# A change to a kernel

A Trainium2 kernel in raw Bass for eight cores. Each change is traced through the code before it is run; then its result is given, and at the end why.

## The inputs

From the reference program:

~~~python
D_MODEL = 1024
BATCH = 8
SEQ = 4096
DEPTH = 4
POOL_WIDTH = D_MODEL // 2
POOL_WINDOWS = (2, 4, 8, 16)
N_POOL_GROUPS = 4
POOL_GROUP = POOL_WIDTH // N_POOL_GROUPS
POOL_MAX_WINDOW = 16
CONV_WIDTH = D_MODEL // 2
CONV_KERNEL = 31
LRU_WIDTH = D_MODEL
LRU_HEADS = 4
LRU_BLOCK = LRU_WIDTH // LRU_HEADS
LRU_CONV = 4
LRU_C = 8.0
N_BRANCHES = 3
IN_WIDTH = 2 * POOL_WIDTH + 3 * CONV_WIDTH + 2 * LRU_WIDTH + N_BRANCHES * D_MODEL
EPS = 1e-6
kernel_name = "hybrid_pool_conv_rglru_gated_trunk"
def setup_inputs(seed: int = 0) -> dict:
    key = jax.random.key(seed)
    ks = jax.random.split(key, 24)
    f32 = jnp.float32
    def nrm(k, shape, fan_in):
        return jax.random.normal(k, shape, f32) * (fan_in ** -0.5)
    def small(k, shape, s=0.01):
        return jax.random.normal(k, shape, f32) * s
    a0 = jax.random.uniform(ks[17], (DEPTH, LRU_WIDTH), f32, 0.9, 0.999)
    sig = a0 ** (1.0 / LRU_C)
    lru_lambda = jnp.log(sig) - jnp.log1p(-sig)
    return {
        "x": jax.random.normal(ks[0], (BATCH, SEQ, D_MODEL), f32),
        "norm_pre": 1.0 + small(ks[1], (DEPTH, D_MODEL), 0.05),
        "w_in": nrm(ks[2], (DEPTH, D_MODEL, IN_WIDTH), D_MODEL),
        "pool_w": nrm(ks[3], (DEPTH, N_POOL_GROUPS, POOL_GROUP, POOL_GROUP), POOL_GROUP),
        "pool_scale": 1.0 + small(ks[4], (DEPTH, POOL_WIDTH), 0.05),
        "w_pool_out": nrm(ks[5], (DEPTH, POOL_WIDTH, D_MODEL), POOL_WIDTH),
        "conv_dw": nrm(ks[6], (DEPTH, CONV_KERNEL, CONV_WIDTH), CONV_KERNEL),
        "conv_b": small(ks[7], (DEPTH, CONV_WIDTH)),
        "conv_ln_g": 1.0 + small(ks[8], (DEPTH, CONV_WIDTH), 0.05),
        "conv_ln_b": small(ks[9], (DEPTH, CONV_WIDTH)),
        "w_conv_out": nrm(ks[10], (DEPTH, CONV_WIDTH, D_MODEL), CONV_WIDTH),
        "lru_conv_w": nrm(ks[11], (DEPTH, LRU_CONV, LRU_WIDTH), LRU_CONV),
        "lru_conv_b": small(ks[12], (DEPTH, LRU_WIDTH)),
        "lru_wa": nrm(ks[13], (DEPTH, LRU_HEADS, LRU_BLOCK, LRU_BLOCK), LRU_BLOCK),
        "lru_ba": small(ks[14], (DEPTH, LRU_WIDTH)),
        "lru_wx": nrm(ks[15], (DEPTH, LRU_HEADS, LRU_BLOCK, LRU_BLOCK), LRU_BLOCK),
        "lru_bx": small(ks[16], (DEPTH, LRU_WIDTH)),
        "lru_lambda": lru_lambda,
        "w_lru_out": nrm(ks[18], (DEPTH, LRU_WIDTH, D_MODEL), LRU_WIDTH),
        "w_out": nrm(ks[19], (DEPTH, D_MODEL, D_MODEL), D_MODEL),
        "norm_post": 1.0 + small(ks[20], (DEPTH, D_MODEL), 0.05),
    }
~~~

## The kernel

This version passes the check below. Parts that the changes do not touch are left out, as marked.

~~~python
import numpy as np
import concourse.bass as bass
import concourse.mybir as mybir
from concourse.bass_utils import run_bass_kernel_spmd
F32 = mybir.dt.float32
F32R = mybir.dt.float32r
BF16 = mybir.dt.bfloat16
AF = mybir.ActivationFunctionType
ALU = mybir.AluOpType
D = 1024
SEQ = 4096
DEPTH = 4
T = 512
NKT = 8
INW = 7680
EPS = 1e-6
NVL = 132
NCONST = 1952
NPH = 4
NG = 16
NSH = 9
HIST = 8
CH = 4096
RING = 5
NSQ = 5
NBF = 6
NCF = 2
NPK = 23
PK_USED = [CH] * 15 + [512, CH, CH, CH, CH, CH, CH, CH]
NSC = 27
SC_USED = PK_USED + [CH] * 4
SETS = {AF.Silu: (1,), AF.Tanh: (1, 2), AF.Exp: (3, 2), AF.Ln: (3,)}
class Op:
    __slots__ = ("eng", "fn", "deps", "order", "sig", "val", "dma_key", "uid", "cost", "lat", "table",
                 "succ", "left", "ready", "due")
    def __init__(self, eng, fn, dma_key=None, uid=0, cost=0.3, lat=0.0, table=()):
        self.eng = eng
        self.fn = fn
# ... lines 39 to 44 left out
        self.cost = cost
# ... lines 46 to 51 left out
class Prog:
    ENGS = ("pe", "act", "dve", "pool", "sp")
    def __init__(self):
        self.all = []
        self.ops = {e: [] for e in self.ENGS}
        self.bufs = {}
        self.n = 0
        self.dma_cnt = {}
    def _dep(self, op, prod, raw):
        if prod is op:
            return
        op.order.append(prod)
        if prod.dma_key is None and prod.eng == op.eng:
            if op.eng == "pe":
                return
        prod.sig = True
        if prod not in op.deps:
            op.deps.append(prod)
    def add(self, eng, fn, reads=(), writes=(), dma_key=None, cost=0.3, lat=0.0, table=()):
        self.n += 1
        op = Op(eng, fn, dma_key, self.n, cost, lat, table)
        for k in reads:
            b = self.bufs.setdefault(k, {"w": [], "r": []})
            for w in b["w"]:
                self._dep(op, w, True)
        for k in writes:
            b = self.bufs.setdefault(k, {"w": [], "r": []})
            for w in b["w"]:
                self._dep(op, w, False)
            for r in b["r"]:
                self._dep(op, r, False)
        for k in reads:
            self.bufs[k]["r"].append(op)
        for k in writes:
            b = self.bufs[k]
            b["w"] = [op]
            b["r"] = []
        self.all.append(op)
        return op
    def arrange(self):
# ... lines 92 to 107 left out
        wait = {e: [] for e in self.ENGS}
# ... lines 109 to 115 left out
        while done < len(self.all):
            best, at = None, 1e18
            for e in self.ENGS:
                if wait[e]:
                    x = max(free[e], min(o.ready for o in wait[e]))
                    if x < at:
                        best, at = e, x
# ... lines 123 to 148 left out
    def emit(self, nc, sems, final_waits):
# ... lines 150 to 159 left out
        def run(ename):
            def body(eng):
                waited = {}
                for op in self.ops[ename]:
                    need = {}
                    for d in op.deps:
                        key = d.dma_key if d.dma_key is not None else d.eng
                        need[key] = max(need.get(key, 0), d.val)
                    for key, val in need.items():
                        if waited.get(key, 0) >= val:
                            continue
                        eng.wait_ge(sems[key], val)
                        waited[key] = val
                    ins = op.fn(eng)
                    if op.dma_key is not None:
                        ins.then_inc(sems[op.dma_key], 16)
                    elif op.sig:
                        ins.then_inc(sems[ename], 1)
                if ename == "sp":
                    for key in final_waits:
                        if key in self.dma_cnt:
                            eng.wait_ge(sems[key], self.dma_cnt[key])
            return body
        with nc.Block() as block:
# ... lines 184 to 186 left out
def build_nc(n_tiles=SEQ // T, depth=DEPTH, debug=False):
    ntok = n_tiles * T
    nc = bass.Bass("TRN2", target_bir_lowering=False, dynamic_dma_scratch_size=1024)
    xT = nc.dram_tensor("xT", [NKT, 128, ntok], F32, kind="ExternalInput").ap()
    wpk = nc.dram_tensor("wpk", [depth, NPK, 128, CH], F32, kind="ExternalInput").ap()
    vecs_d = nc.dram_tensor("vecs", [128, DEPTH * NVL], F32, kind="ExternalInput").ap()
    cst_d = nc.dram_tensor("cst", [128, NCONST], F32, kind="ExternalInput").ap()
    oT = nc.dram_tensor("oT", [NKT, 128, ntok], F32, kind="ExternalOutput").ap()
    wsc = nc.dram_tensor("wsc", [depth, NSC, 128, CH], BF16, kind="Internal").ap()
    xsc = nc.dram_tensor("xsc", [NKT, 128, ntok], F32, kind="Internal").ap()
    P = Prog()
    import contextlib
    es = contextlib.ExitStack()
    with es:
        def sb(name, shape, dt):
            return es.enter_context(nc.sbuf_tensor(name, shape, dt))
        X = sb("X", [128, 2, NKT, T], F32)
        H = sb("H", [128, 2, NKT, T], BF16)
        UP = sb("UP", [128, 4, T], BF16)
        UC = sb("UC", [128, 4, T], BF16)
        UL = sb("UL", [128, 8, T], BF16)
        MB = sb("MB", [128, 8, T], BF16)
        M = sb("M", [128, 8, T], F32)
        RSTD = sb("RSTD", [128, 2, T], F32)
        PTOKS = sb("PTOKS", [128, T], BF16)
        HST = sb("HST", [128, 8], F32)
        C = sb("C", [128, 4, NPH, 128], BF16)
        CP = sb("CP", [128, NG, HIST + 128], BF16)
        SIL = MB[:, 0:4, :].rearrange("p f (g n) -> p f g n", g=4)
        M8 = sb("M8", [128, NG, NPH, 32], BF16)
        TAP = sb("TAP", [128, NG * NSH * NPH], BF16)
        EB = sb("EB", [128, 32], BF16)
        BONES = sb("BONES", [128, 128], F32R)
        R = sb("R", [128, 8, T + 4], BF16)
        FP = sb("FP", [128, 12, T], F32)
        FS = sb("FS", [128, 2, T], F32)
        PT = sb("PT", [128, 4, T], BF16)
        BP = sb("BP", [128, NBF, T], BF16)
        RNG = sb("RNG", [128, RING, CH], BF16)
        VEC = sb("VEC", [128, DEPTH * NVL], F32)
        DV = sb("DV", [128, DEPTH * 40], F32)
        TMPV = sb("TMPV", [128, 4 * 32], F32)
        ONES = sb("ONES", [128, 128], F32R)
        EPSD = sb("EPSD", [128, 4], F32)
        SQ = sb("SQ", [128, NSQ, T], F32R)
        LNA = sb("LNA", [128, 4, T], F32R)
        CF = sb("CF", [128, NCF, T], F32)
        BAND = sb("BAND", [128, 12, 128], BF16)
        PS = es.enter_context(nc.psum_tensor("PS", [128, 8, T], F32))
        dma_keys = (["xi0", "xi1", "xo0", "xo1", "vec", "cst", "cst1", "cst2", "cst3", "cst4", "tap", "cn", "pw"] + [f"cp{i}" for i in range(4)] + [f"wb{i}" for i in range(RING)]
                    + [f"ring{i}" for i in range(RING)] + [f"rc{i}" for i in range(RING)] + [f"wc{i}" for i in range(4)])
        sems = {k: es.enter_context(nc.semaphore(k)) for k in ["pe", "act", "dve", "pool", "sp"] + dma_keys}
        rot = {"b": 0, "p": 0, "c": 0, "q": 0, "wc": 0}
        def turn(kind, n):
            i = rot[kind] % n
            rot[kind] += 1
            return i
        def btile():
            i = turn("b", NBF)
            return BP[:, i, :], f"BP{i}"
        def qtile():
            i = turn("q", NSQ)
            return SQ[:, i, :], f"SQ{i}"
        def pbank():
            i = turn("p", 7)
            return PS[:, i, :], f"PS{i}"
        def mm(out, lhsT, rhs, start, stop, reads, writes, n=512):
            return P.add("pe", lambda e: e.matmul(out, lhsT, rhs, start=start, stop=stop), reads, writes,
                         cost=0.0025 + n * 0.00042, lat=0.2)
        def act(out, in_, func, reads, writes, bias=None, scale=None, n=512):
            kw = {}
            if bias is not None:
                kw["bias"] = bias
            if scale is not None:
                kw["scale"] = scale
            return P.add("act", lambda e: e.activation(out, in_, func, **kw), reads, writes,
                         cost=0.06 + n * 0.00086, lat=0.2, table=SETS.get(func, ()))
        def vcost(eng, n):
            return 0.1 + n * 0.0011 if eng == "dve" else 0.2 + n * 0.0021
        def tt(eng, out, in0, in1, op, reads, writes, n=512):
            return P.add(eng, lambda e: e.tensor_tensor(out, in0, in1, op), reads, writes, cost=vcost(eng, n), lat=0.1)
        def ts(eng, out, in0, s1, op0, reads, writes, s2=None, op1=None, n=512):
            if op1 is None:
                return P.add(eng, lambda e: e.tensor_scalar(out, in0, s1, None, op0), reads, writes, cost=vcost(eng, n), lat=0.1)
            return P.add(eng, lambda e: e.tensor_scalar(out, in0, s1, s2, op0, op1), reads, writes, cost=vcost(eng, n), lat=0.1)
        def stt(out, in0, scalar, in1, op0, op1, reads, writes, n=512):
            return P.add("dve", lambda e: e.scalar_tensor_tensor(out, in0, scalar, in1, op0, op1), reads, writes,
                         cost=vcost("dve", n), lat=0.1)
        def cp(eng, out, in_, reads, writes, n=512):
            return P.add(eng, lambda e: e.tensor_copy(out, in_), reads, writes, cost=vcost(eng, n), lat=0.1)
        def dma(out, in_, key, reads, writes, eng="sp", mb=1.0):
            return P.add(eng, lambda e: e.dma_start(out=out, in_=in_), reads, writes, dma_key=key,
                         cost=1.0 if eng == "pool" else 0.1, lat=3.5 * mb)
        dma(VEC[:], vecs_d[:, :], "vec", [], ["VEC"], mb=0.4)
        dma(BAND[:].rearrange("p a b -> p (a b)"), cst_d[:, 256:1792], "cst1", [], ["BAND"], eng="pool", mb=0.5)
        dma(EB[:], cst_d[:, 1792:1824], "cst3", [], ["EB"], eng="pool", mb=0.1)
        dma(FS[:, 0, 0:128], cst_d[:, 128:256], "cst2", [], ["FS0"], mb=0.1)
        cp("dve", ONES[:], FS[:, 0, 0:128], ["FS0"], ["ONES"], n=128)
        dma(FS[:, 1, 0:128], cst_d[:, 1824:1952], "cst4", [], ["FS1"], mb=0.1)
        cp("dve", BONES[:], FS[:, 1, 0:128], ["FS1"], ["BONES"], n=128)
        P.add("pool", lambda e: e.memset(EPSD[:, 0:1], float(D * EPS)), [], ["EPSD"])
        P.add("pool", lambda e: e.memset(EPSD[:, 1:2], float(EPS)), [], ["EPSD"])
        P.add("pool", lambda e: e.memset(EPSD[:, 2:3], 1.0), [], ["EPSD"])
        P.add("pool", lambda e: e.memset(EPSD[:, 3:4], float(4.0 * D * EPS)), [], ["EPSD"])
        EPSH = sb("EPSH", [128, 1], F32)
        P.add("pool", lambda e: e.memset(EPSH[:], float(np.log(0.5))), [], ["EPSH"])
        for l in range(depth):
            vb = l * NVL
            db = l * 40
            ts("dve", DV[:, db:db + 8], VEC[:, vb:vb + 8], 32.0, ALU.mult, ["VEC"], ["DV"], n=8)
            ts("dve", DV[:, db + 8:db + 16], VEC[:, vb + 8:vb + 16], 32.0, ALU.mult, ["VEC"], ["DV"], n=8)
            tb = l * 32
            e_ = TMPV[:, tb:tb + 8]
            u_ = TMPV[:, tb + 8:tb + 16]
            d_ = TMPV[:, tb + 16:tb + 24]
            q_ = TMPV[:, tb + 24:tb + 32]
            act(e_, VEC[:, vb + 92:vb + 100], AF.Exp, ["VEC"], ["TMPV"], scale=-1.0, n=8)
            ts("dve", u_, e_, 1.0, ALU.add, ["TMPV"], ["TMPV"], n=8)
            ts("dve", d_, u_, -1.0, ALU.add, ["TMPV"], ["TMPV"], s2=1e-30, op1=ALU.max, n=8)
            P.add("dve", lambda e, d_=d_: e.reciprocal(d_, d_), ["TMPV"], ["TMPV"])
            tt("dve", q_, e_, d_, ALU.mult, ["TMPV"], ["TMPV"], n=8)
            act(u_, u_, AF.Ln, ["TMPV"], ["TMPV"], n=8)
            tt("dve", u_, u_, q_, ALU.mult, ["TMPV"], ["TMPV"], n=8)
            ts("dve", DV[:, db + 16:db + 24], u_, -4.0, ALU.mult, ["TMPV"], ["DV"], n=8)
            ts("dve", DV[:, db + 24:db + 32], VEC[:, vb + 76:vb + 84], 0.5, ALU.mult, ["VEC"], ["DV"], n=8)
            ts("dve", DV[:, db + 32:db + 40], VEC[:, vb + 84:vb + 92], 0.5, ALU.mult, ["VEC"], ["DV"], n=8)
        def taps(l):
            dma(TAP[:], wpk[l, 15, :, 512:512 + NG * NSH * NPH], "tap", [], ["TAP"], eng="pool", mb=0.3)
        def last_shift(l):
            tt("dve", M8[:].rearrange("p g q f -> p (g q) f"), EB[:].unsqueeze(1).broadcast_to([128, 64, 32]),
               TAP[:, 512:576].unsqueeze(2).broadcast_to([128, 64, 32]), ALU.mult, ["EB", "TAP"], ["M8"], n=2048)
        nslot = [0]
        def next_chunk(l, t, c):
            i = nslot[0]
            nslot[0] += 1
            s = i % RING
            used = SC_USED[c]
            key = f"RNG{s}"
            mbs = used / 4096.0
            save = False
            if t == 0 and 23 <= c < 27:
                src = TAP[:, (c - 23) * 128:(c - 22) * 128]
                for h in range(0, 128, 32):
                    tt("dve", RNG[:, s, h * 32:(h + 32) * 32].rearrange("p (m f) -> p m f", f=32),
                       EB[:].unsqueeze(1).broadcast_to([128, 32, 32]),
                       src[:, h:h + 32].unsqueeze(2).broadcast_to([128, 32, 32]), ALU.mult, ["EB", "TAP"], [key], n=1024)
                save = True
            elif l == 0 and (t == 0 or (t == 1 and c % 2 == 0 and 0 < c < NPK)):
                dma(RNG[:, s, 0:used], wpk[l, c, :, 0:used], f"rc{s}", [], [key], eng="pool", mb=2 * mbs)
                save = t == 1 or c % 2 == 1
            else:
                dma(RNG[:, s, 0:used], wsc[l, c, :, 0:used], f"ring{s}", [f"WSC{l}_{c}"], [key], mb=mbs)
            if save:
                dma(wsc[l, c, :, 0:used], RNG[:, s, 0:used], f"wb{s}", [key], [f"WSC{l}_{c}"], mb=mbs)
            return RNG[:, s, :], key
        def fold(l):
            wt, wtk = RNG[:, nslot[0] % RING, :], f"RNG{nslot[0] % RING}"
            dma(wt, wpk[l, 0], f"rc{nslot[0] % RING}", [], [wtk], eng="pool", mb=2)
            nslot[0] += 1
            s = nslot[0] % RING
            out, ok = RNG[:, s, :], f"RNG{s}"
            nslot[0] += 1
            pw, pwk = btile()
            dma(pw, wpk[l, 15, :, 0:512], "pw", [], [pwk], eng="pool", mb=0.3)
            for kt in range(NKT):
                ps, pk = pbank()
                for g in range(4):
                    mm(ps[:, g * 128:(g + 1) * 128], wt[:, g * 1024 + kt * 128:g * 1024 + (kt + 1) * 128], pw[:, g * 128:(g + 1) * 128],
                       True, True, [wtk, pwk], [pk], n=128)
                act(out[:, kt * 512:(kt + 1) * 512], ps, AF.Copy, [pk], [ok])
            dma(wsc[l, 0], out, f"wb{s}", [ok], [f"WSC{l}_0"])
            return out, ok
        def cast_weights(l, c, when):
            used = SC_USED[c]
            q = turn("wc", 4)
            dma(wsc[l, c, :, 0:used], wpk[l, c, :, 0:used], f"wc{q}", [when], [f"WSC{l}_{c}", f"WCQ{q}"], eng="pool",
                mb=3 * used / 4096.0)
        SUMB = (PS[:, 7, :], "PS7")
        class NormSum:
            def __init__(self):
                self.n = 0
                self.tiles = []
                self.ready = []
            def add(self, src, reads):
                a, k = qtile()
                act(a, src, AF.Square, reads, [k])
                self.tiles.append((a, k))
                self.n += 1
                if self.n % 2 == 0:
                    self.join(self.n // 2 - 1, 2)
                if self.n % 4 == 0:
                    self.ready.append(self.tiles.pop())
            def join(self, i, n):
                (a, ak), (b, bk) = self.tiles[-2:]
                tt("pool", b, a.bitcast(F32), b.bitcast(F32), ALU.add, [ak, bk], [bk])
                self.tiles.pop(-2)
                if self.n % 4 == 0:
                    (a, ak), (b, bk) = self.tiles[-2:]
                    tt("pool", b, a.bitcast(F32), b.bitcast(F32), ALU.add, [ak, bk], [bk])
                    self.tiles.pop(-2)
            def step(self, i):
                a, k = self.ready[i]
                mm(SUMB[0], ONES[:], a, i == 0, i == NKT // 4 - 1, ["ONES", k], [SUMB[1]])
        def colsum(tiles, ones, onek):
            ps, pk = pbank()
            for i, (a, k) in enumerate(tiles):
                mm(ps, ones[:], a, i == 0, i == len(tiles) - 1, [onek, k], [pk])
            return ps, pk
        def rsqrt_of(out, ok, ps, pk, eps):
            act(out, ps, AF.Ln, [pk, "EPSD"], [ok], bias=eps)
            act(out, out, AF.Exp, [ok], [ok], scale=-0.5)
        def proj(w, wk, ncol, src, srck, nk=NKT):
            ps, pk = pbank()
            for kt in range(nk):
                mm(ps, w[:, kt, ncol:ncol + 128], src[:, kt, :], kt == 0, kt == nk - 1, [srck(kt), wk], [pk])
            return ps, pk
        class Tile:
            def __init__(self, l, t):
                self.l, self.t = l, t
                self.xcb = {}
                self.par = (l * n_tiles + t) % 2
                self.vb, self.db = l * NVL, l * 40
                self.tok = slice(t * T, (t + 1) * T)
                self.Xs = X[:, self.par]
                self.Hs = H[:, self.par]
            def vcol(self, off, i=0):
                return VEC[:, self.vb + off + i:self.vb + off + i + 1]
            def dcol(self, off, i=0):
                return DV[:, self.db + off + i:self.db + off + i + 1]
            def xk(self, i):
                return f"X{self.par}_{i}"
            def hk(self, i):
                return f"H{self.par}_{i}"
            def chunk(self, c, nk=NKT):
                w, wk = next_chunk(self.l, self.t, c)
                return w[:, 0:nk * (SC_USED[c] // nk)].rearrange("p (k f) -> p k f", k=nk), wk
            def hproj(self, w, wk, ncol):
                return proj(w, wk, ncol, self.Hs, self.hk)
            def load(self):
                src = xT if self.l == 0 else xsc
                dma(self.Xs, src[:, :, self.tok].rearrange("k p t -> p k t"), f"xi{self.par}",
                    [f"XD{self.t}"], [self.xk(k) for k in range(NKT)], mb=2)
            def front(self):
                ns = NormSum()
                for kt in range(NKT):
                    ns.add(self.Xs[:, kt, :], [self.xk(kt)])
                yield
                ns.step(0)
                yield
                ns.step(1)
                ps, pk = SUMB
                rs = RSTD[:, 0, :]
                rsqrt_of(rs, "RS0", ps, pk, EPSD[:, 0:1])
                for kt in range(NKT):
                    stt(self.Hs[:, kt, :], self.Xs[:, kt, :], self.dcol(0, kt), rs, ALU.mult, ALU.mult,
                        [self.xk(kt), "DV", "RS0"], [self.hk(kt)])
            def glu(self):
                allcp = [f"CP{p}_{g}" for p in range(4) for g in range(4)]
                if self.t == 0:
                    P.add("pool", lambda e: e.memset(CP[:, :, 0:HIST], 0.0), [], allcp)
                else:
                    cp("pool", CP[:, :, 0:HIST], CP[:, :, 128:128 + HIST], allcp, allcp, n=NG * HIST)
                w2, k2 = self.chunk(2)
                w3, k3 = self.chunk(3)
                for ft in range(4):
                    psv, pkv = self.hproj(w2, k2, ft * 128)
                    psg, pkg = self.hproj(w3, k3, ft * 128)
                    f, fk = FS[:, ft % 2, :], f"FS{ft % 2}"
                    f3 = f.rearrange("p (q n) -> p q n", q=NPH)
                    act(f3, psg.rearrange("p (n q) -> p q n", q=NPH), AF.Tanh, [pkg], [fk], scale=0.5)
                    stt(C[:, ft], f3, 1.0, psv.rearrange("p (n q) -> p q n", q=NPH), ALU.add, ALU.mult, [pkv, fk], [f"C{ft}"])
                for g4 in range(4):
                    for p in range(NPH):
                        dma(CP[p * 32:(p + 1) * 32, g4:NG:4, HIST:HIST + 128], C[g4 * 32:(g4 + 1) * 32, :, p, :], f"cp{g4}",
                            [f"C{f}" for f in range(4)], [f"CP{p}_{g4}"], mb=0.03)
            def rval(self):
                if self.t == 0:
                    P.add("pool", lambda e: e.memset(R[:, :, 0:3], 0.0), [], [f"R{f}" for f in range(8)])
                    P.add("pool", lambda e: e.memset(HST[:], 0.0), [], [f"HST{f}" for f in range(8)])
                else:
                    cp("pool", R[:, :, 0:3], R[:, :, T:T + 3], [f"R{f}" for f in range(8)], [f"R{f}" for f in range(8)], n=24)
                for half in range(2):
                    w, wk = self.chunk(5 + half)
                    for f4 in range(4):
                        ft = half * 4 + f4
                        ps, pk = self.hproj(w, wk, f4 * 128)
                        act(R[:, ft, 3:3 + T], ps, AF.Copy, [pk], [f"R{ft}"])
                        yield
            def pval(self):
                w, wk = fold(0) if self.l == self.t == 0 else next_chunk(self.l, self.t, 0)
                w = w.rearrange("p (k f) -> p k f", k=NKT)
                if self.t > 0:
                    cp("pool", PTOKS[:], PT[:, 3, :], ["PT3"], ["PTOKS"])
                for t4 in range(4):
                    ps, pk = pbank()
                    for kt in range(NKT):
                        mm(ps, self.Hs[:, kt, t4 * 128:(t4 + 1) * 128], w[:, kt, :], kt == 0, kt == NKT - 1,
                           [self.hk(kt), wk], [pk])
                    act(PT[:, t4, :], ps, AF.Copy, [pk], [f"PT{t4}"])
            def gate(self, c, dst, name, base=0):
                w, wk = self.chunk(c)
                for f in range(4):
                    ps, pk = self.hproj(w, wk, f * 128)
                    act(dst[:, base + f, :], ps, AF.Silu, [pk], [f"{name}{base + f}"])
            def band(self):
                for g in range(4):
                    ps, pk = pbank()
                    for t4 in range(4):
                        first = self.t == 0 and t4 == 0
                        mm(ps[:, t4 * 128:(t4 + 1) * 128], PT[:, t4, g * 128:(g + 1) * 128], BAND[:, (8 + g) if first else g, :],
                           True, first, [f"PT{t4}", "BAND"], [pk], n=128)
                        if not first:
                            prv, prvk = (PTOKS[:], "PTOKS") if t4 == 0 else (PT[:, t4 - 1, :], f"PT{t4 - 1}")
                            mm(ps[:, t4 * 128:(t4 + 1) * 128], prv[:, g * 128:(g + 1) * 128], BAND[:, 4 + g, :],
                               False, True, [prvk, "BAND"], [pk], n=128)
                    stt(UP[:, g, :], ps, self.vcol(16, g), UP[:, g, :], ALU.mult, ALU.mult, [pk, "VEC", f"UP{g}"], [f"UP{g}"])
            def conv(self, ft):
                w, wk0 = next_chunk(self.l, self.t, 23 + ft)
                ps, pk = pbank()
                for g4 in range(4):
                    g = ft * 4 + g4
                    for m in range(NSH):
                        wm, wk = (w[:, (g4 * 8 + m) * 128:(g4 * 8 + m + 1) * 128], wk0) if m < 8 else (
                            M8[:, g].rearrange("p q f -> p (q f)"), "M8")
                        mm(ps[:, g4 * 128:(g4 + 1) * 128], wm, CP[:, g, HIST - m:HIST - m + 128], m == 0, m == NSH - 1,
                           [f"CP{p}_{g4}" for p in range(4)] + [wk], [pk], n=128)
                cb = VEC[:, self.vb + 20 + ft * 4:self.vb + 24 + ft * 4].unsqueeze(2).broadcast_to([128, 4, 128])
                tt("dve", LNA[:, ft, :].rearrange("p (g n) -> p g n", g=4), ps.rearrange("p (g n) -> p g n", g=4), cb, ALU.add,
                   [pk, "VEC"], [f"LNA{ft}"])
            def lnorm(self):
# ... lines 517 to 533 left out
                for ft in range(4):
                    x = LNA[:, ft, :].bitcast(F32).rearrange("p (g n) -> p g n", g=4)
                    a, ak = M[:, 4 + ft, :].rearrange("p (g n) -> p g n", g=4), f"M{4 + ft}"
                    stt(a, s1.unsqueeze(1).broadcast_to([128, 4, 128]), -1.0 / 512.0, x, ALU.mult, ALU.add,
                        [f"LNA{ft}", "FS0"], [ak])
                    tt("dve", a, a, s2.unsqueeze(1).broadcast_to([128, 4, 128]), ALU.mult, [ak, "FS1"], [ak])
                    for g4 in range(4):
                        g = ft * 4 + g4
                        act(SIL[:, ft, g4, :], a[:, g4, :], AF.Silu, [ak, "VEC"] + ([f"MB{ft}"] if g4 else []),
                            [f"SIL{g}"] + ([] if g4 else [f"MB{ft}"]), bias=self.vcol(52, g), scale=self.vcol(36, g), n=128)
                for g4 in range(4):
                    for q in range(NPH):
                        dma(C[g4 * 32:(g4 + 1) * 32, :, q, :], SIL[q * 32:(q + 1) * 32, :, g4, :], "cn",
                            [f"SIL{f * 4 + g4}" for f in range(4)] + [f"MB{f}" for f in range(4)], [f"CN{q}_{g4}"], mb=0.03)
                for ft in range(4):
                    tt("pool", UC[:, ft, :].rearrange("p (n q) -> p n q", q=NPH), C[:, ft].rearrange("p q n -> p n q"),
                       UC[:, ft, :].rearrange("p (n q) -> p n q", q=NPH), ALU.mult,
                       [f"CN{q}_{g4}" for q in range(4) for g4 in range(4)] + [f"C{ft}", f"UC{ft}"], [f"UC{ft}"])
            def lfp(self, hd, k):
                i = (hd % 2) * 6 + k
                return FP[:, i, :], f"FP{i}"
            def lru_weights(self):
                wax, self.waxk = next_chunk(self.l, self.t, 16)
                self.wav = wax[:, 0:2048].rearrange("p (h k f) -> p h k f", h=4, k=2)
                self.wxv = wax[:, 2048:4096].rearrange("p (h k f) -> p h k f", h=4, k=2)
            def lru_conv(self, hd):
                xcb = []
                for f2 in range(2):
                    ft = hd * 2 + f2
                    a, ak = self.lfp(hd, f2)
                    for k in range(4):
                        wk = self.vcol(100 + ft * 4 + k)
                        if k == 0:
                            ts("dve", a, R[:, ft, 0:T], wk, ALU.mult, [f"R{ft}", "VEC"], [ak], s2=self.vcol(68, ft), op1=ALU.add)
                        else:
                            stt(a, R[:, ft, k:k + T], wk, a, ALU.mult, ALU.add, [f"R{ft}", "VEC", ak], [ak])
                    b, bk = btile()
                    act(b, a, AF.Copy, [ak], [bk])
                    xcb.append((b, bk))
                self.xcb[hd] = xcb
            def lru_gates(self, hd):
                xcb = self.xcb[hd]
                for f2 in range(2):
                    ft = hd * 2 + f2
                    psr, pkr = pbank()
                    for k2 in range(2):
                        mm(psr, self.wav[:, hd, k2, f2 * 128:(f2 + 1) * 128], xcb[k2][0], k2 == 0, k2 == 1,
                           [xcb[k2][1], self.waxk], [pkr])
                    psi, pki = pbank()
                    for k2 in range(2):
                        mm(psi, self.wxv[:, hd, k2, f2 * 128:(f2 + 1) * 128], xcb[k2][0], k2 == 0, k2 == 1,
                           [xcb[k2][1], self.waxk], [pki])
                    rg, rgk = self.lfp(hd, 2 + f2)
                    ig, igk = self.lfp(hd, 4 + f2)
                    act(rg, psr, AF.Tanh, [pkr, "DV"], [rgk], bias=self.dcol(24, ft), scale=0.5)
                    act(ig, psi, AF.Tanh, [pki, "DV"], [igk], bias=self.dcol(32, ft), scale=0.5)
            def lru_scan(self, hd):
                for f2 in range(2):
                    ft = hd * 2 + f2
                    xc, xck = self.lfp(hd, f2)
                    av, avk = self.lfp(hd, 2 + f2)
                    ig, igk = self.lfp(hd, 4 + f2)
                    act(av, av, AF.Exp, [avk, "DV"], [avk], scale=self.dcol(16, ft), bias=self.dcol(16, ft))
                    stt(xc, ig, 1.0, xc, ALU.add, ALU.mult, [igk, xck], [xck])
                    stt(ig, av, float(1.0 - 2.0 ** -24), av, ALU.min, ALU.mult, [avk], [igk])
                    act(ig, ig, AF.Ln, [igk, "EPSD"], [igk], bias=EPSD[:, 2:3], scale=-1.0)
                    act(ig, ig, AF.Exp, [igk, "EPSH"], [igk], bias=EPSH[:], scale=0.5)
                    tt("dve", xc, xc, ig, ALU.mult, [xck, igk], [xck])
                    P.add("dve", lambda e, av=av, xc=xc, ig=ig, ini=HST[:, ft:ft + 1]: e.tensor_tensor_scan(
                        ig, av, xc, ini, ALU.mult, ALU.add), [avk, xck, f"HST{ft}"], [igk], cost=1.3, lat=0.1)
                    cp("pool", HST[:, ft:ft + 1], ig[:, T - 1:T], [igk], [f"HST{ft}"], n=1)
                    tt("pool", UL[:, ft, :], ig, UL[:, ft, :], ALU.mult, [igk, f"UL{ft}"], [f"UL{ft}"])
            def merge(self, bi):
                wy, wg, U, nk, uname = [(17, (9, 10), UP, 4, "UP"), (18, (11, 12), UC, 4, "UC"),
                                        ((19, 20), (13, 14), UL, 8, "UL")][bi]
                for half in range(2):
# ... lines 610 to 614 left out
                    for j4 in range(4):
                        j = half * 4 + j4
                        psg, pkg = self.hproj(g, gk, j4 * 128)
                        psy, pky = proj(y, yk, j4 * 128 if bi == 2 else j * 128, U, lambda kt: f"{uname}{kt}", nk)
                        ci = turn("c", NCF)
                        f, fk = CF[:, ci, :], f"CF{ci}"
                        act(f, psg, AF.Tanh, [pkg], [fk], scale=0.5)
                        if bi == 0:
                            stt(M[:, j, :], f, 1.0, psy, ALU.add, ALU.mult, [pky, fk], [f"M{j}"])
                        else:
                            stt(f, f, 1.0, psy, ALU.add, ALU.mult, [pky, fk], [fk])
                            if bi == 1:
                                tt("pool", M[:, j, :], M[:, j, :], f, ALU.add, [f"M{j}", fk], [f"M{j}"])
                            else:
                                tt("pool", MB[:, j, :], M[:, j, :], f, ALU.add, [f"M{j}", fk], [f"MB{j}"])
                        yield
            def wout(self):
                ns = NormSum()
                for half in range(2):
                    w, wk = self.chunk(21 + half)
                    for j4 in range(4):
                        j = half * 4 + j4
                        ps, pk = proj(w, wk, j4 * 128, MB, lambda kt: f"MB{kt}")
                        act(M[:, j, :], ps, AF.Copy, [pk], [f"M{j}"])
                        ns.add(ps, [pk])
                        if j == 7:
                            ns.step(0)
                yield
                yield
                yield
                ns.step(1)
                rs = RSTD[:, 1, :]
                rsqrt_of(rs, "RS1", SUMB[0], SUMB[1], EPSD[:, 3:4])
                for j in range(NKT):
                    stt(M[:, j, :], M[:, j, :], self.dcol(8, j), rs, ALU.mult, ALU.mult, [f"M{j}", "DV", "RS1"], [f"M{j}"])
                    tt("dve" if j % 2 == 0 else "pool", self.Xs[:, j, :], self.Xs[:, j, :], M[:, j, :], ALU.add,
                       [self.xk(j), f"M{j}"], [self.xk(j)])
                dst = oT if self.l == depth - 1 else xsc
                dma(dst[:, :, self.tok].rearrange("k p t -> p k t"), self.Xs, f"xo{self.par}",
                    [self.xk(k) for k in range(NKT)], [f"XD{self.t}"], mb=2)
        def run(steps):
            for _ in steps:
                pass
        seq = [Tile(l, t) for l in range(depth) for t in range(n_tiles)]
        late = iter(())
        seq[0].load()
        taps(0)
        run(seq[0].front())
        for n, cur in enumerate(seq):
            nxt = seq[n + 1] if n + 1 < len(seq) else None
            casts = []
            if cur.l + 1 < depth:
                casts = [c for c in range(1, NPK) if c != 15 and (2 + c % (n_tiles - 2) if cur.l == 0 else c % n_tiles) == cur.t]
            def some_casts(n, when):
                for c in casts[:n]:
                    cast_weights(cur.l + 1, c, when)
                del casts[:n]
            some_casts(1, cur.hk(0))
            if cur.t == min(1, n_tiles - 1) and cur.l + 1 < depth:
                taps(cur.l + 1)
            if cur.t == 0:
                last_shift(cur.l)
            cur.glu()
            if cur.t == min(6, n_tiles - 1) and cur.l + 1 < depth:
                fold(cur.l + 1)
            tail = seq[n - 1].wout() if n else iter(())
            next(tail, None)
            for _ in cur.rval():
                next(tail, None)
            run(tail)
            cur.lru_conv(0)
            cur.lru_conv(1)
            cur.conv(0)
            cur.pval()
            some_casts(1, "R7")
            cur.conv(1)
            cur.gate(7, UL, "UL", 0)
            cur.lru_weights()
            cur.lru_gates(0)
            cur.lru_scan(0)
            cur.gate(1, UP, "UP")
            cur.lru_gates(1)
            cur.lru_scan(1)
            cur.lru_conv(2)
            cur.lru_conv(3)
            cur.conv(2)
            cur.band()
            cur.gate(4, UC, "UC")
            cur.conv(3)
            cur.gate(8, UL, "UL", 4)
            some_casts(9, "C3")
# ... lines 706 to 708 left out
            cur.lru_scan(2)
            if nxt is not None:
                nxt.load()
            for j, _ in enumerate(cur.merge(0)):
                if j == 3:
                    cur.lru_gates(3)
                    cur.lru_scan(3)
            fr = nxt.front() if nxt is not None else iter(())
            next(fr, None)
            for j, _ in enumerate(cur.merge(1)):
                if j >= 6:
                    next(fr, None)
            for j, _ in enumerate(cur.merge(2)):
                if j == 3:
                    run(fr)
        run(seq[-1].wout())
        P.arrange()
        P.emit(nc, sems, dma_keys)
    return nc
def _band_consts():
    cst = np.zeros((128, NCONST), np.float32)
    cst[:, 0:128] = np.eye(128, dtype=np.float32)
    cst[:, 128:256] = 1.0
    tp = np.arange(128)[:, None]
    t = np.arange(128)[None, :]
    for g, w in enumerate((2, 4, 8, 16)):
# ... lines 735 to 739 left out
        b0f = np.where((lag >= 0) & (lag <= w - 1), 1.0 / cnt, 0.0) - (lag == 0)
        cst[:, 256 + g * 128:256 + (g + 1) * 128] = b0
        cst[:, 768 + g * 128:768 + (g + 1) * 128] = b1
        cst[:, 1280 + g * 128:1280 + (g + 1) * 128] = b0f
    cst[:, 1792:1824] = 0.5 * np.tile(np.eye(32, dtype=np.float32), (4, 1))
    cst[:, 1824:1952] = np.kron(np.eye(4), np.ones((32, 32)))
    return cst
def _pack(inputs, depth):
    f = lambda k: np.asarray(inputs[k], dtype=np.float32)
    w_in = f("w_in")
    wpk = np.zeros((depth, NPK, 128, CH), np.float32)
    vecs = np.zeros((128, DEPTH * NVL), np.float32)
    def kmaj(w):
        K, N = w.shape
        return w.reshape(K // 128, 128, N).transpose(1, 0, 2).reshape(128, -1)
    def colv(v):
        return v.reshape(-1, 128).T
    for l in range(depth):
        wpk[l, 0] = kmaj(np.ascontiguousarray(w_in[l][:, 0:512].T))
# ... lines 759 to 765 left out
        wpk[l, 17] = kmaj(f("w_pool_out")[l])
        wpk[l, 18] = kmaj(f("w_conv_out")[l])
        wpk[l, 19] = kmaj(f("w_lru_out")[l][:, 0:512])
        wpk[l, 20] = kmaj(f("w_lru_out")[l][:, 512:1024])
        wpk[l, 21] = kmaj(f("w_out")[l][:, 0:512])
        wpk[l, 22] = kmaj(f("w_out")[l][:, 512:1024])
        vb = l * NVL
# ... lines 773 to 775 left out
        for off, name in ((20, "conv_b"), (36, "conv_ln_g"), (52, "conv_ln_b")):
            vecs[:, vb + off:vb + off + NG] = np.tile(f(name)[l].reshape(NG, 32).T, (NPH, 1))
# ... lines 778 to 784 left out
        tap = np.zeros((NPH, 32, NG, NSH * NPH), np.float32)
        for p in range(NPH):
            tap[p, :, :, p:p + 31] = lag
        tap = tap.reshape(128, NG, NSH * NPH)
# ... lines 789 to 791 left out
def run(inputs, n_tiles=SEQ // T, depth=DEPTH, n_cores=8, trace=False, debug=False):
    x = np.asarray(inputs["x"], dtype=np.float32)
    ntok = n_tiles * T
    wpk, vecs = _pack(inputs, depth)
    cst = _band_consts()
    nc = build_nc(n_tiles, depth, debug)
    in_maps = []
    for b in range(n_cores):
        xT = np.ascontiguousarray(x[b, :ntok, :].T).reshape(NKT, 128, ntok)
        in_maps.append({"xT": xT, "wpk": wpk, "vecs": vecs, "cst": cst})
    res = run_bass_kernel_spmd(nc, in_maps, core_ids=list(range(n_cores)), trace=trace)
    out = np.stack([r["oT"].reshape(D, ntok).T for r in res.results], axis=0)
    return out, res
def kernel(**inputs):
    out, _ = run(inputs)
    return np.ascontiguousarray(out.astype(np.float32))
~~~

## The check

Each version is built for the chip and then run in the instruction-level simulator with its race detector on. The run must end, and the outputs must be finite and agree with the reference within bounds. A version can fail by a data race, a semaphore race, a deadlock, NaN or inf, wrong values, a read of memory that it has not written, or a refusal by the build. The simulator fills memory that was never written with NaN and refuses most reads of bytes that still belong to an earlier tile.

## Change 1, to the kernel above

~~~diff
--- before.py
+++ after.py
@@ -233,7 +233,7 @@
         CF = sb("CF", [128, NCF, T], F32)
         BAND = sb("BAND", [128, 12, 128], BF16)
         PS = es.enter_context(nc.psum_tensor("PS", [128, 8, T], F32))
-        dma_keys = (["xi0", "xi1", "xo0", "xo1", "vec", "cst", "cst1", "cst2", "cst3", "cst4", "tap", "cn", "pw"] + [f"cp{i}" for i in range(4)] + [f"wb{i}" for i in range(RING)]
+        dma_keys = (["xi0", "xi1", "xo0", "xo1", "vec", "cst", "cst1", "cst3", "tap", "cn", "pw"] + [f"xf{i}" for i in range(NKT)] + [f"xl{i}" for i in range(NKT)] + [f"cp{i}" for i in range(4)] + [f"wb{i}" for i in range(RING)]
                     + [f"ring{i}" for i in range(RING)] + [f"rc{i}" for i in range(RING)] + [f"wc{i}" for i in range(4)])
         sems = {k: es.enter_context(nc.semaphore(k)) for k in ["pe", "act", "dve", "pool", "sp"] + dma_keys}
         rot = {"b": 0, "p": 0, "c": 0, "q": 0, "wc": 0}
@@ -280,9 +280,11 @@
         dma(VEC[:], vecs_d[:, :], "vec", [], ["VEC"], mb=0.4)
         dma(BAND[:].rearrange("p a b -> p (a b)"), cst_d[:, 256:1792], "cst1", [], ["BAND"], eng="pool", mb=0.5)
         dma(EB[:], cst_d[:, 1792:1824], "cst3", [], ["EB"], eng="pool", mb=0.1)
-        dma(FS[:, 0, 0:128], cst_d[:, 128:256], "cst2", [], ["FS0"], mb=0.1)
+        P.add("dve", lambda e: e.memset(FS[:, 0, 0:128], 1.0), [], ["FS0"], cost=0.2)
         cp("dve", ONES[:], FS[:, 0, 0:128], ["FS0"], ["ONES"], n=128)
-        dma(FS[:, 1, 0:128], cst_d[:, 1824:1952], "cst4", [], ["FS1"], mb=0.1)
+        P.add("dve", lambda e: e.memset(FS[:, 1, 0:128], 0.0), [], ["FS1"])
+        for q in range(NPH):
+            P.add("dve", lambda e, q=q: e.memset(FS[q * 32:(q + 1) * 32, 1, q * 32:(q + 1) * 32], 1.0), [], ["FS1"])
         cp("dve", BONES[:], FS[:, 1, 0:128], ["FS1"], ["BONES"], n=128)
         P.add("pool", lambda e: e.memset(EPSD[:, 0:1], float(D * EPS)), [], ["EPSD"])
         P.add("pool", lambda e: e.memset(EPSD[:, 1:2], float(EPS)), [], ["EPSD"])
@@ -293,23 +295,23 @@
         for l in range(depth):
             vb = l * NVL
             db = l * 40
-            ts("dve", DV[:, db:db + 8], VEC[:, vb:vb + 8], 32.0, ALU.mult, ["VEC"], ["DV"], n=8)
-            ts("dve", DV[:, db + 8:db + 16], VEC[:, vb + 8:vb + 16], 32.0, ALU.mult, ["VEC"], ["DV"], n=8)
+            ts("dve", DV[:, db:db + 8], VEC[:, vb:vb + 8], 32.0, ALU.mult, ["VEC"], [f"DVh{l}"], n=8)
+            ts("dve", DV[:, db + 8:db + 16], VEC[:, vb + 8:vb + 16], 32.0, ALU.mult, ["VEC"], [f"DVp{l}"], n=8)
             tb = l * 32
             e_ = TMPV[:, tb:tb + 8]
             u_ = TMPV[:, tb + 8:tb + 16]
             d_ = TMPV[:, tb + 16:tb + 24]
             q_ = TMPV[:, tb + 24:tb + 32]
-            act(e_, VEC[:, vb + 92:vb + 100], AF.Exp, ["VEC"], ["TMPV"], scale=-1.0, n=8)
-            ts("dve", u_, e_, 1.0, ALU.add, ["TMPV"], ["TMPV"], n=8)
-            ts("dve", d_, u_, -1.0, ALU.add, ["TMPV"], ["TMPV"], s2=1e-30, op1=ALU.max, n=8)
-            P.add("dve", lambda e, d_=d_: e.reciprocal(d_, d_), ["TMPV"], ["TMPV"])
-            tt("dve", q_, e_, d_, ALU.mult, ["TMPV"], ["TMPV"], n=8)
-            act(u_, u_, AF.Ln, ["TMPV"], ["TMPV"], n=8)
-            tt("dve", u_, u_, q_, ALU.mult, ["TMPV"], ["TMPV"], n=8)
-            ts("dve", DV[:, db + 16:db + 24], u_, -4.0, ALU.mult, ["TMPV"], ["DV"], n=8)
-            ts("dve", DV[:, db + 24:db + 32], VEC[:, vb + 76:vb + 84], 0.5, ALU.mult, ["VEC"], ["DV"], n=8)
-            ts("dve", DV[:, db + 32:db + 40], VEC[:, vb + 84:vb + 92], 0.5, ALU.mult, ["VEC"], ["DV"], n=8)
+            act(e_, VEC[:, vb + 92:vb + 100], AF.Exp, ["VEC"], [f"TMPV{l}"], scale=-1.0, n=8)
+            ts("dve", u_, e_, 1.0, ALU.add, [f"TMPV{l}"], [f"TMPV{l}"], n=8)
+            ts("dve", d_, u_, -1.0, ALU.add, [f"TMPV{l}"], [f"TMPV{l}"], s2=1e-30, op1=ALU.max, n=8)
+            P.add("dve", lambda e, d_=d_: e.reciprocal(d_, d_), [f"TMPV{l}"], [f"TMPV{l}"])
+            tt("dve", q_, e_, d_, ALU.mult, [f"TMPV{l}"], [f"TMPV{l}"], n=8)
+            act(u_, u_, AF.Ln, [f"TMPV{l}"], [f"TMPV{l}"], n=8)
+            tt("dve", u_, u_, q_, ALU.mult, [f"TMPV{l}"], [f"TMPV{l}"], n=8)
+            ts("dve", DV[:, db + 16:db + 24], u_, -4.0, ALU.mult, [f"TMPV{l}"], [f"DVl{l}"], n=8)
+            ts("dve", DV[:, db + 24:db + 32], VEC[:, vb + 76:vb + 84], 0.5, ALU.mult, ["VEC"], [f"DVl{l}"], n=8)
+            ts("dve", DV[:, db + 32:db + 40], VEC[:, vb + 84:vb + 92], 0.5, ALU.mult, ["VEC"], [f"DVl{l}"], n=8)
         def taps(l):
             dma(TAP[:], wpk[l, 15, :, 512:512 + NG * NSH * NPH], "tap", [], ["TAP"], eng="pool", mb=0.3)
         def last_shift(l):
@@ -332,7 +334,8 @@
                        src[:, h:h + 32].unsqueeze(2).broadcast_to([128, 32, 32]), ALU.mult, ["EB", "TAP"], [key], n=1024)
                 save = True
             elif l == 0 and (t == 0 or (t == 1 and c % 2 == 0 and 0 < c < NPK)):
-                dma(RNG[:, s, 0:used], wpk[l, c, :, 0:used], f"rc{s}", [], [key], eng="pool", mb=2 * mbs)
+                dma(RNG[:, s, 0:used], wpk[l, c, :, 0:used], f"rc{s}", [f"X0_{NKT - 1}"] if 0 < i < RING else [], [key],
+                    eng="pool", mb=2 * mbs)
                 save = t == 1 or c % 2 == 1
             else:
                 dma(RNG[:, s, 0:used], wsc[l, c, :, 0:used], f"ring{s}", [f"WSC{l}_{c}"], [key], mb=mbs)
@@ -424,6 +427,10 @@
                 return proj(w, wk, ncol, self.Hs, self.hk)
             def load(self):
                 src = xT if self.l == 0 else xsc
+                if self.l == self.t == 0:
+                    for k in range(NKT):
+                        dma(self.Xs[:, k, :], src[k, :, self.tok], f"xf{k}", [], [self.xk(k)], mb=0.25)
+                    return
                 dma(self.Xs, src[:, :, self.tok].rearrange("k p t -> p k t"), f"xi{self.par}",
                     [f"XD{self.t}"], [self.xk(k) for k in range(NKT)], mb=2)
             def front(self):
@@ -439,7 +446,7 @@
                 rsqrt_of(rs, "RS0", ps, pk, EPSD[:, 0:1])
                 for kt in range(NKT):
                     stt(self.Hs[:, kt, :], self.Xs[:, kt, :], self.dcol(0, kt), rs, ALU.mult, ALU.mult,
-                        [self.xk(kt), "DV", "RS0"], [self.hk(kt)])
+                        [self.xk(kt), f"DVh{self.l}", "RS0"], [self.hk(kt)])
             def glu(self):
                 allcp = [f"CP{p}_{g}" for p in range(4) for g in range(4)]
                 if self.t == 0:
@@ -585,15 +592,15 @@
                            [xcb[k2][1], self.waxk], [pki])
                     rg, rgk = self.lfp(hd, 2 + f2)
                     ig, igk = self.lfp(hd, 4 + f2)
-                    act(rg, psr, AF.Tanh, [pkr, "DV"], [rgk], bias=self.dcol(24, ft), scale=0.5)
-                    act(ig, psi, AF.Tanh, [pki, "DV"], [igk], bias=self.dcol(32, ft), scale=0.5)
+                    act(rg, psr, AF.Tanh, [pkr, f"DVl{self.l}"], [rgk], bias=self.dcol(24, ft), scale=0.5)
+                    act(ig, psi, AF.Tanh, [pki, f"DVl{self.l}"], [igk], bias=self.dcol(32, ft), scale=0.5)
             def lru_scan(self, hd):
                 for f2 in range(2):
                     ft = hd * 2 + f2
                     xc, xck = self.lfp(hd, f2)
                     av, avk = self.lfp(hd, 2 + f2)
                     ig, igk = self.lfp(hd, 4 + f2)
-                    act(av, av, AF.Exp, [avk, "DV"], [avk], scale=self.dcol(16, ft), bias=self.dcol(16, ft))
+                    act(av, av, AF.Exp, [avk, f"DVl{self.l}"], [avk], scale=self.dcol(16, ft), bias=self.dcol(16, ft))
                     stt(xc, ig, 1.0, xc, ALU.add, ALU.mult, [igk, xck], [xck])
                     stt(ig, av, float(1.0 - 2.0 ** -24), av, ALU.min, ALU.mult, [avk], [igk])
                     act(ig, ig, AF.Ln, [igk, "EPSD"], [igk], bias=EPSD[:, 2:3], scale=-1.0)
@@ -646,10 +653,14 @@
                 rs = RSTD[:, 1, :]
                 rsqrt_of(rs, "RS1", SUMB[0], SUMB[1], EPSD[:, 3:4])
                 for j in range(NKT):
-                    stt(M[:, j, :], M[:, j, :], self.dcol(8, j), rs, ALU.mult, ALU.mult, [f"M{j}", "DV", "RS1"], [f"M{j}"])
+                    stt(M[:, j, :], M[:, j, :], self.dcol(8, j), rs, ALU.mult, ALU.mult, [f"M{j}", f"DVp{self.l}", "RS1"], [f"M{j}"])
                     tt("dve" if j % 2 == 0 else "pool", self.Xs[:, j, :], self.Xs[:, j, :], M[:, j, :], ALU.add,
                        [self.xk(j), f"M{j}"], [self.xk(j)])
                 dst = oT if self.l == depth - 1 else xsc
+                if self is seq[-1]:
+                    for j in range(NKT):
+                        dma(dst[j, :, self.tok], self.Xs[:, j, :], f"xl{j}", [self.xk(j)], [f"XL{j}"], mb=0.25)
+                    return
                 dma(dst[:, :, self.tok].rearrange("k p t -> p k t"), self.Xs, f"xo{self.par}",
                     [self.xk(k) for k in range(NKT)], [f"XD{self.t}"], mb=2)
         def run(steps):
@@ -674,7 +685,8 @@
                 taps(cur.l + 1)
             if cur.t == 0:
                 last_shift(cur.l)
-            cur.glu()
+            if n:
+                cur.glu()
             if cur.t == min(6, n_tiles - 1) and cur.l + 1 < depth:
                 fold(cur.l + 1)
             tail = seq[n - 1].wout() if n else iter(())
@@ -682,10 +694,15 @@
             for _ in cur.rval():
                 next(tail, None)
             run(tail)
+            if not n:
+                cur.glu()
             cur.lru_conv(0)
             cur.lru_conv(1)
-            cur.conv(0)
+            if n:
+                cur.conv(0)
             cur.pval()
+            if not n:
+                cur.conv(0)
             some_casts(1, "R7")
             cur.conv(1)
             cur.gate(7, UL, "UL", 0)
~~~

### Trace

1. Diff in order.
- `dma_keys`: "cst2" and "cst4" go; `xf0..xf7` and `xl0..xl7` come.
- Constants: FS[:,0,0:128] and FS[:,1,0:128] are filled by DVE memsets instead of DMA, then copied to ONES and BONES.
- Setup keys: "DV" splits into DVh{l}, DVp{l}, DVl{l}; "TMPV" into TMPV{l}.
- `next_chunk`: the wpk DMA also reads key X0_7 when 0 < i < 5.
- `load`: the first tile comes in as eight DMAs.
- `front`, `lru_gates`, `lru_scan`, `wout`: reads renamed to the new keys.
- `wout`: the last tile leaves as eight DMAs with keys XL{j}.
- Main loop: for n == 0, `glu` follows `rval`, and `conv(0)` follows `pval`.

2. Semaphores. The key list now holds 11 single names, 8 + 8 for xf and xl, 4 cp, 5 wb, 5 ring, 5 rc and 4 wc, which is 50. With the five engine names that makes 55, against 256 per core by the Trainium skill (overview page). Does a printed line still use cst2 or cst4? Both users are removed in the same hunk; the remaining constant DMAs use cst1 and cst3. `P.emit(nc, sems, dma_keys)` passes the whole list as final waits, so the xl keys are waited on at the end.

3. Constants. ONES previously came from `cst[:, 128:256] = 1.0`; memset to 1.0 gives the same values. BONES came from `np.kron(np.eye(4), np.ones((32, 32)))`. The new code zeroes 128 by 128, then for q = 0, 1, 3 sets partitions 0:32, 32:64, 96:128 at columns 0:32, 32:64, 96:128 to 1.0; q = 2 sets 64:96. That is the same block diagonal. Each AP starts at a quadrant boundary and is fp32 in SBUF on VectorE, which can write it.
Are the five FS1 memsets ordered, given overlapping bytes? Each has writes ["FS1"], so `_dep` runs against the previous one. The same-engine exemption covers only "pe", so DVE gets `prod.sig = True` and a semaphore wait. The copy reads "FS1" and waits for the last memset, which stands behind the others. The lambda binds `q=q`, so late binding does not bite. The first `glu` writes to FS0 and FS1 wait for the copies as readers. Clean.

4. TMPV{l}. Slices are `tb = l * 32`, with 8-column parts at 0, 8, 16, 24: layer 0 uses 0:32, layer 3 uses 96:128. They are disjoint, so dropping order between layers is safe. Within a layer each op reads and writes the same key, so the chain remains, ACT and DVE crossings included.

5. DV keys. Columns db+0:8 are DVh, 8:16 DVp, 16:40 DVl. Consumers: `self.dcol(0, kt)` reads 0..7 under DVh; `self.dcol(8, j)` reads 8..15 under DVp; `dcol(24, ft)`, `dcol(32, ft)` and `dcol(16, ft)` read 16..39 under DVl. All match. DVl has three writers and `b["w"] = [op]` keeps only the last. Does a reader miss the first? Each later writer has a WAW dependence on the earlier one, with a wait, so the last one's signal follows all three. All writers sit in the setup loop, before the first reader is added. Does an unprinted line still name "DV"? Part of lnorm and merge is left out; all 40 columns are accounted for by printed readers, and nothing is claimed about the rest.

6. First load. `dma(self.Xs[:, k, :], src[k, :, self.tok], f"xf{k}", ...)` moves [128, 512] to [128, 512], eight disjoint pieces with one semaphore each, used once. `front` squares kt with key X0_kt, so each reader waits on its own xf. The dropped XD0 read concerned xT, which nothing writes. Tile 0's output goes to xsc under XD0, and layer 1's load reads XD0, so that order stays. X0_k is then rewritten by tile 0's `wout`, with Square and stt readers registered. Key xi0 now starts at tile 2; its count begins from zero in `dma_cnt`, which is harmless because values accumulate per key.

7. The gate on X0_7. Which DMAs carry it? At n = 0 the slots go: rval chunks 5, 6 at i = 0, 1; glu chunks 2, 3 at i = 2, 3; then `fold` takes i = 4 for wt and i = 5 for its output, outside `next_chunk`. So chunks 6, 2 and 3 wait on xf7 reaching 16. Could this close a cycle? The xf DMAs are on SP, have no read keys and write fresh buffers, so they wait for nothing. Dependences always point to earlier-added ops; the scheduler body is partly left out. The gated DMAs become readers of X0_7, so the later write of X0_7 in `wout` waits on their rc keys; those DMAs wait only for xf7. No cycle.

8. Ring reuse after reordering, n = 0. i = 5 is slot 0, the fold output, which held chunk 5. Its readers, the rval matmuls and the wb0 save (c odd), are registered under RNG0, and the first ACT copy into RNG0 waits on them. `conv(0)` is i = 6, slot 1, formerly chunk 6: matmul readers only, ordered by RNG1. The next wb0 user is the fold save, behind the copies that waited for the first wb0. `conv(1)` is i = 7, slot 2, `gate(7)` i = 8, chunk 16 at i = 9, as before the change, since the same seven slots precede. Later slot lifetimes do not move.
Do values in wsc change? Chunks 5 and 3 are saved at t = 0, chunks 2 and 6 at t = 1, by number and not by order.

9. Reordered data. `glu` at n = 0 needs H0 and CP only: memset CP, C written, CP filled by DMA under CP{p}_{g4}; `conv(0)` after `pval` reads those keys. `rval` touches R, HST and PSUM. pbank rotation shifts, yet each bank is tracked by PS{i}, and every group finishes inside its own proj before the bank is reused. btile order is unchanged: four from `lru_conv`, then pw in fold. TAP is loaded by `taps(0)` before either conv. `tail` is empty at n = 0, so nothing in it moves against glu. For n > 0 the branch repeats the former order.

10. Last store. `self is seq[-1]` is evaluated when wout runs, after seq exists. For j = 0, 3, 7 the DMA reads X key j, written by DVE for even j and Pool for odd, so it waits on that engine. Destinations oT[j, :, 3584:4096] are disjoint, unread, and each has its own xl key, ending at 16. The generator's `return` ends it cleanly under `run`. Other tiles' xo keys are still in the final wait.

11. Weighing. No fault stands. The riskiest new access is the split DV reading, where a reader might use columns under the wrong name; the column ranges `db + 16` to `db + 40` written under DVl and read as `dcol(16/24/32)` close it. Next is the ring slot 0 reuse by `fold`, closed by writes [ok] against RNG0's readers. The forecast is that the version passes.

Verdict before the run: it passes the check (chance of passing: 92 in 100).

### Result

The version passed the check. It also gave the right result on a Trainium2 chip.

## Why change 1 passed

A near version failed with a data race:

~~~text
RaceCondition: Serialization hazard (Pool instruction with Q7 core 0 writing SBUF partitions 96-111 then Pool instruction with Q7 core 6 writing SBUF partitions 96-111): the earlier instruction is Pool instruction #19 and engine Pool is only synchronized with Pool instructions through #17 when the current instruction issues; two Q7 cores both reading, or both writing, the same 16 SBUF partitions at the same time can corrupt data and hang the Pool engine (seen on trn2 hardware). Make the Pool engine wait for the earlier instruction's completion before it issues the current one.
Earlier instruction:
[cut]
~~~

From that version to this one:

~~~diff
--- before.py
+++ after.py
@@ -283,7 +283,7 @@
         P.add("dve", lambda e: e.memset(FS[:, 0, 0:128], 1.0), [], ["FS0"], cost=0.2)
         cp("dve", ONES[:], FS[:, 0, 0:128], ["FS0"], ["ONES"], n=128)
-        P.add("pool", lambda e: e.memset(FS[:, 1, 0:128], 0.0), [], ["FS1"])
+        P.add("dve", lambda e: e.memset(FS[:, 1, 0:128], 0.0), [], ["FS1"])
         for q in range(NPH):
-            P.add("pool", lambda e, q=q: e.memset(FS[q * 32:(q + 1) * 32, 1, q * 32:(q + 1) * 32], 1.0), [], ["FS1"])
+            P.add("dve", lambda e, q=q: e.memset(FS[q * 32:(q + 1) * 32, 1, q * 32:(q + 1) * 32], 1.0), [], ["FS1"])
         cp("dve", BONES[:], FS[:, 1, 0:128], ["FS1"], ["BONES"], n=128)
         P.add("pool", lambda e: e.memset(EPSD[:, 0:1], float(D * EPS)), [], ["EPSD"])
~~~

The version passes: each constant memset, each renamed key and each new DMA keeps its ordering, and BONES has the same 0/1 values as before. The most breakable place is the block-diagonal fill of FS, whose memsets start at partitions 0, 32, 64 and 96. The line that keeps it right is `P.add("dve", lambda e, q=q: e.memset(FS[q * 32:(q + 1) * 32, 1, ...` with "dve".

With "pool", Q7 cores are counted from the operand's start partition (the settled rule). The memset for q = 3 therefore has core 0 on partitions 96-111. The later instruction has core 6 there, so it starts at 0. Among the printed Pool compute instructions only this memset has core 0 on those partitions, so it is the earlier one; which instruction is the later one is not shown, since the details are cut.

The two write different buffers under different keys, so `_dep` adds no wait between them: the message says Pool was synchronized only through #17 when #19 was the earlier instruction. Among the FS1 memsets the shared key does add waits. On DVE no Q7 core is involved, and the printed Pool compute operands all start at partition 0.

The trace in hindsight. The forecast was right. Step 3 decided it by checking the memsets on VectorE, but it weighed only values, keys and operand legality. It did not say why Pool would fail, and step 11 ranked the DV names as the main risk.

Step 4 is false: "each op reads and writes the same key". Of the eight ops, the first reads VEC, the last writes DVl{l}, and six do both; the chain still holds.

Step 9 is false: "needs H0 and CP only". `glu` also uses ring chunks 2 and 3, FS, C and PSUM banks; keys order those too. Its "every group finishes inside its own proj" is false as well: the groups of `conv` and `pval` run in loops of their own, and the PS{i} keys still order each bank's reuse.

The pass settles the doubt on an unseen "DV" reader (step 5) in the simulator, and the partly unseen scheduler in step 7. The counts 50 and 55 recount correctly.

To carry over. When a change moves fills of partition slices onto an engine, check whether that engine is Pool: an operand starting at 32, 64 or 96 puts different Q7 cores on the same partitions as a neighbour starting at 0, and disjoint bytes or keys then supply no wait.
